# A change to a kernel

A Trainium2 kernel in Tile. Each change is traced through the code before it is run; then its result is given, and at the end why.

## The reference

~~~python
import math
import jax, jax.numpy as jnp
from jax import lax
import numpy as np
D_MODEL = 1024
BATCH = 1
SEQ = 512
DEPTH = 1
HEAD_DIM = 64
SWA_HEADS = 8
SWA_KV_HEADS = 2
SWA_GROUP = SWA_HEADS // SWA_KV_HEADS
WINDOW = 128
DIFF_HEADS = 4
DIFF_VDIM = 2 * HEAD_DIM
BLOCK = 128
D_FF = 2816
CONV_WIDTH = 3
RMS_EPS = 1e-6
NEG_INF = -1e30
SWA_Q = SWA_HEADS * HEAD_DIM
SWA_KV = SWA_KV_HEADS * HEAD_DIM
DIFF_QK = DIFF_HEADS * 2 * HEAD_DIM
DIFF_V = DIFF_HEADS * DIFF_VDIM
IN_COLS = SWA_Q + 2 * SWA_KV + 2 * DIFF_QK + DIFF_V + 2 * D_MODEL
kernel_name = "hybrid_swa_sink_diffattn_alibi_convffn_adaln"
def _rmsnorm(x, g):
    xf = x.astype(jnp.float32)
    y = xf * lax.rsqrt(jnp.mean(xf * xf, axis=-1, keepdims=True) + RMS_EPS)
    return (y * g.astype(jnp.float32)).astype(x.dtype)
def _alibi_slopes(n):
    return jnp.array([2.0 ** (-8.0 * (i + 1) / n) for i in range(n)], dtype=jnp.float32)
def _sliding_window_attention(q, k, v, sinks, slopes):
    b, s, _, d = q.shape
    nb = s // BLOCK
    qb = q.reshape(b, nb, BLOCK, SWA_KV_HEADS, SWA_GROUP, d)
    def with_prev(t):
        tb = t.reshape(b, nb, BLOCK, SWA_KV_HEADS, d)
        prev = jnp.concatenate([jnp.zeros_like(tb[:, :1]), tb[:, :-1]], axis=1)
        return jnp.concatenate([prev, tb], axis=2)
    kb, vb = with_prev(k), with_prev(v)
    scores = jnp.einsum('bnqkgd,bnskd->bnkgqs', qb, kb).astype(jnp.float32) * (d ** -0.5)
    qi = jnp.arange(BLOCK)[:, None]
    kj = jnp.arange(2 * BLOCK)[None, :]
    delta = qi + BLOCK - kj
    key_pos = jnp.arange(nb)[:, None, None] * BLOCK - BLOCK + kj[None]
    valid = (delta >= 0) & (delta < WINDOW) & (key_pos >= 0)
    bias = -slopes[:, :, None, None] * delta.astype(jnp.float32)
    scores = jnp.where(valid[None, :, None, None], scores + bias, NEG_INF)
    sink = jnp.broadcast_to(sinks.astype(jnp.float32).reshape(SWA_KV_HEADS, SWA_GROUP, 1, 1),
                            scores.shape[:-1] + (1,))
    probs = jax.nn.softmax(jnp.concatenate([scores, sink], axis=-1), axis=-1)[..., :-1]
    out = jnp.einsum('bnkgqs,bnskd->bnqkgd', probs.astype(v.dtype), vb)
    return out.reshape(b, s, SWA_HEADS * d)
def _diff_attention(q, k, v, lam, lam_init, subln_g, slopes):
    b, s = q.shape[:2]
    nb = s // BLOCK
    qb = jnp.moveaxis(q.reshape(b, nb, BLOCK, DIFF_HEADS, 2, HEAD_DIM), 1, 0)
    key_pos = jnp.arange(s)
    scale = HEAD_DIM ** -0.5
    def block_fn(args):
        qblk, n = args
        scores = jnp.einsum('bqhmd,bshmd->bhmqs', qblk, k).astype(jnp.float32) * scale
        q_pos = n * BLOCK + jnp.arange(BLOCK)
        delta = q_pos[:, None] - key_pos[None, :]
        scores = scores - slopes[:, None, None, None] * delta.astype(jnp.float32)
        scores = jnp.where(delta >= 0, scores, NEG_INF)
        p = jax.nn.softmax(scores, axis=-1)
        a = p[:, :, 0] - lam * p[:, :, 1]
        return jnp.einsum('bhqs,bshe->bqhe', a.astype(v.dtype), v)
    out = lax.map(block_fn, (qb, jnp.arange(nb)))
    out = jnp.moveaxis(out, 0, 1).reshape(b, s, DIFF_HEADS, DIFF_VDIM)
    out = _rmsnorm(out, subln_g) * (1.0 - lam_init)
    return out.reshape(b, s, DIFF_V)
def _conv_ffn(h, w_up, conv_w, conv_b, w_down):
    u = h @ w_up
    a, g = jnp.split(u, 2, axis=-1)
    s = a.shape[1]
    ap = jnp.pad(a, ((0, 0), (CONV_WIDTH - 1, 0), (0, 0)))
    a = ap[:, 0:s] * conv_w[0] + ap[:, 1:s + 1] * conv_w[1] + ap[:, 2:s + 2] * conv_w[2] + conv_b
    return (jax.nn.gelu(a, approximate=False) * g) @ w_down
def setup_inputs(seed: int = 0) -> dict:
    key = jax.random.key(seed)
    ks = jax.random.split(key, 20)
    nrm = lambda k, shape, s: jax.random.normal(k, shape, jnp.float32) * s
    D = D_MODEL
    return {
        "x": nrm(ks[0], (BATCH, SEQ, D), 1.0),
        "c": nrm(ks[1], (BATCH, D), 1.0),
        "w_ada": nrm(ks[2], (DEPTH, D, 6 * D), 0.5 * D ** -0.5),
        "b_ada": nrm(ks[3], (DEPTH, 6 * D), 0.02),
        "norm1_g": 1.0 + nrm(ks[4], (DEPTH, D), 0.02),
        "w_in": nrm(ks[5], (DEPTH, D, IN_COLS), D ** -0.5),
        "swa_sinks": nrm(ks[6], (DEPTH, SWA_HEADS), 1.0),
        "diff_lambda": nrm(ks[7], (DEPTH, 4, HEAD_DIM), 0.1),
        "diff_subln_g": 1.0 + nrm(ks[8], (DEPTH, DIFF_VDIM), 0.02),
        "w_branch_swa": nrm(ks[9], (DEPTH, SWA_Q, D), SWA_Q ** -0.5),
        "w_branch_diff": nrm(ks[10], (DEPTH, DIFF_V, D), DIFF_V ** -0.5),
        "w_out": nrm(ks[11], (DEPTH, D, D), D ** -0.5),
        "norm2_g": 1.0 + nrm(ks[12], (DEPTH, D), 0.02),
        "w_up": nrm(ks[13], (DEPTH, D, 2 * D_FF), D ** -0.5),
        "conv_w": nrm(ks[14], (DEPTH, CONV_WIDTH, D_FF), CONV_WIDTH ** -0.5),
        "conv_b": nrm(ks[15], (DEPTH, D_FF), 0.02),
        "w_down": nrm(ks[16], (DEPTH, D_FF, D), D_FF ** -0.5),
        "final_g": 1.0 + nrm(ks[17], (D,), 0.02),
    }
def reference(x, c, w_ada, b_ada, norm1_g, w_in, swa_sinks, diff_lambda, diff_subln_g,
              w_branch_swa, w_branch_diff, w_out, norm2_g, w_up, conv_w, conv_b, w_down, final_g):
    b, s, _ = x.shape
    sizes = [SWA_Q, SWA_KV, SWA_KV, DIFF_QK, DIFF_QK, DIFF_V, D_MODEL, D_MODEL]
    points = [int(p) for p in np.cumsum(sizes)[:-1]]
    slopes_swa = _alibi_slopes(SWA_HEADS).reshape(SWA_KV_HEADS, SWA_GROUP)
    slopes_diff = _alibi_slopes(DIFF_HEADS)
    cs = jax.nn.silu(c)
    for l in range(DEPTH):
        mod = cs @ w_ada[l] + b_ada[l]
        shift1, scale1, gate1, shift2, scale2, gate2 = [m[:, None, :] for m in jnp.split(mod, 6, axis=-1)]
        h = _rmsnorm(x, norm1_g[l]) * (1.0 + scale1) + shift1
        proj = h @ w_in[l]
        qa, ka, va, qd, kd, vd, ga, gd = jnp.split(proj, points, axis=-1)
        out_a = _sliding_window_attention(
            qa.reshape(b, s, SWA_HEADS, HEAD_DIM),
            ka.reshape(b, s, SWA_KV_HEADS, HEAD_DIM),
            va.reshape(b, s, SWA_KV_HEADS, HEAD_DIM),
            swa_sinks[l], slopes_swa)
        lam_init = 0.8 - 0.6 * math.exp(-0.3 * l)
        lp = diff_lambda[l].astype(jnp.float32)
        lam = jnp.exp(jnp.sum(lp[0] * lp[1])) - jnp.exp(jnp.sum(lp[2] * lp[3])) + lam_init
        out_d = _diff_attention(
            qd.reshape(b, s, DIFF_HEADS, 2, HEAD_DIM),
            kd.reshape(b, s, DIFF_HEADS, 2, HEAD_DIM),
            vd.reshape(b, s, DIFF_HEADS, DIFF_VDIM),
            lam, lam_init, diff_subln_g[l], slopes_diff)
        merged = (jax.nn.sigmoid(ga) * (out_a @ w_branch_swa[l])
                  + jax.nn.sigmoid(gd) * (out_d @ w_branch_diff[l]))
        x = x + gate1 * (merged @ w_out[l])
        h2 = _rmsnorm(x, norm2_g[l]) * (1.0 + scale2) + shift2
        x = x + gate2 * _conv_ffn(h2, w_up[l], conv_w[l], conv_b[l], w_down[l])
    return _rmsnorm(x, final_g)
_drawn_inputs = setup_inputs
def setup_inputs(seed=0):
    import zlib
    import numpy as np
    out = dict(_drawn_inputs(seed))
    spreads = {}
    factors = {'norm1_g': 8.0,
     'swa_sinks': 100.505,
     'diff_lambda': 3.973,
     'diff_subln_g': 27.309,
     'norm2_g': 8.0,
     'conv_b': 22.233,
     'final_g': 24.826}
    for name, (base, spread) in spreads.items():
        noise = np.random.default_rng([zlib.crc32(name.encode()), seed]).standard_normal(out[name].shape)
        drawn = base * np.exp(spread * noise) if base else spread * noise
        out[name] = __import__('jax').numpy.asarray(drawn.astype(out[name].dtype))
    for name, factor in factors.items():
        out[name] = (out[name] * factor).astype(out[name].dtype)
    return out
~~~

## The kernel

This version passes the check below. Parts that the changes do not touch are left out, as marked.

~~~python
from contextlib import ExitStack
import concourse.bass as bass
import concourse.tile as tile
from concourse import mybir
from concourse.masks import make_identity
from concourse._compat import with_exitstack
F32 = mybir.dt.float32
F32R = mybir.dt.float32r
AF = mybir.ActivationFunctionType
ALU = mybir.AluOpType
PSUM = bass.MemoryType.PSUM
P = 128
D = 1024
S = 512
KT = D // P
NT = S // P
DFF = 2816
FT = DFF // P
EPS = 1e-6
# ... lines 20 to 24 left out
HP = 100000
# ... lines 26 to 31 left out
ROW_LAG = (8, 8, 6, 7)
# ... lines 33 to 36 left out
NCOL = 161
G1COL = NCOL + 16
G2COL = NCOL + 24
# ... lines 40 to 60 left out
):
# ... lines 62 to 64 left out
    def pool(name, bufs=1, space=None, stack=ctx):
        kw = {} if space is None else {"space": space}
        return stack.enter_context(tc.tile_pool(name=name, bufs=bufs, reuse_waits="tile", **kw))
    cpool = pool("const")
# ... lines 69 to 71 left out
    dp = pool("rows", space=bass.MemoryType.DRAM)
    def bank(tag, bufs, shape, name, dt=F32):
# ... lines 74 to 80 left out
    def vbank(name, shape=(P, S)):
        return bank("v", 1, list(shape), name)
    def raw_tile(shape, name):
        return wp.tile(shape, F32, tag="raw", bufs=4, name=name)
    def to_rows(dst, lo, n, name):
        turned = vbank(name, (P, P))
        nc.tensor.transpose(turned, cols[:, lo + n - P : lo + n], ident)
        part = cpool.tile([32, P], F32, tag="part", name=name + "p")
        with tc.high_priority(offset=2 * HP):
            nc.scalar.copy(part, turned[96:])
        d = dp.tile([n, P], F32, name=name + "d")
        nc.gpsimd.dma_start(d, part[32 - n :])
        nc.gpsimd.dma_start(dst, d.rearrange("k q -> (k q)").partition_broadcast(P))
# ... lines 94 to 106 left out
    ident = cpool.tile([P, P], F32, name="ident")
    make_identity(nc, ident)
    ones = cpool.tile([P, P], F32, name="ones")
    nc.gpsimd.memset(ones, 1.0)
    warm = cpool.tile([P, 1], F32, name="warm")
    nc.vector.memset(warm, 0.0)
    nc.scalar.activation(warm, warm, AF.Exp)
    hold = cpool.tile([P, 1], F32, name="hold")
    mhalf = cpool.tile([P, 4], F32, name="mhalf")
    nc.gpsimd.memset(mhalf, -0.5)
    cols = cpool.tile([P, NCOL + 64], F32, name="cols")
    nc.scalar.dma_start(cols[:, :NCOL], columns)
    ccol, bsh, bsc1 = cols[:, 0:8], cols[:, 8:16], cols[:, 16:24]
    blate, n1g, n2g = cols[:, 24:56], cols[:, 56:64], cols[:, 64:72]
    cv, sublnc = cols[:, 72:160], cols[:, 160:161]
    sink = cpool.tile([P, 8], F32, name="sink")
    lamv = cpool.tile([P, 4, 64], F32, name="lamv")
    root_in = [None]
    def rstd_start(ssq, n, d, wpool, plus=None):
        ms = wpool.tile([P, n], F32, tag="rs_a", bufs=3, name="ms")
        if plus is None:
            nc.vector.tensor_scalar(ms, ssq, 1.0 / d, EPS, ALU.mult, ALU.add)
        else:
            root_in[0] = nc.vector.scalar_tensor_tensor(ms, ssq, 1.0 / d, plus, ALU.mult, ALU.add)
        r0 = wpool.tile([P, n], F32, tag="rs_c", bufs=3, name="r0")
        nc.gpsimd.tensor_tensor(r0, ms, mhalf[:, :n], ALU.pow)
        return ms, r0
    def rstd_end(dst, ms, r0, n, wpool):
        t = wpool.tile([P, n], F32, tag="rs_b", bufs=3, name="rt")
        if n == 1:
            nc.vector.scalar_tensor_tensor(t, r0, r0, ms, ALU.mult, ALU.mult)
        else:
            nc.vector.tensor_mul(t, r0, r0)
            nc.vector.tensor_mul(t, t, ms)
        nc.vector.scalar_tensor_tensor(dst, t, -3.0, r0, ALU.add, ALU.mult)
    def root_start(ssq, d, wpool, plus):
        r0 = wpool.tile([P, 1], F32, tag="rs_c", bufs=3, name="r0")
        nc.scalar.activation(r0, ssq, AF.Sqrt, bias=plus, scale=1.0 / d)
        ms = wpool.tile([P, 1], F32, tag="rs_a", bufs=3, name="ms")
        nc.vector.scalar_tensor_tensor(ms, ssq, 1.0 / d, plus, ALU.mult, ALU.add)
        return ms, r0
    def root_end(dst, ms, r0, wpool):
        nc.vector.reciprocal(r0, r0)
        rstd_end(dst, ms, r0, 1, wpool)
    def root_table(behind):
        nc.scalar.activation(warm, behind, AF.Sqrt, scale=0.0)
    def rstd_m2(dst, ssq, n, d, wpool, plus=None):
        rstd_end(dst, *rstd_start(ssq, n, d, wpool, plus), n, wpool)
    def parts_of(n):
        a = big.tile([P, 6, S], F32R, tag=f"h{n}A", name=f"hT{n}A")
        b = big.tile([P, 2, S], F32R, tag=f"h{n}B", name=f"hT{n}B")
        return [a[:, k] for k in range(6)] + [b[:, k] for k in range(2)]
    hTh, hTl = parts_of("h"), parts_of("l")
    p1 = ExitStack()
    pp = pool("p1", stack=p1)
    xT = big.tile([P, KT // 2, 2 * S], F32, tag="qa", name="xT")
    adaw, w0, wts = {}, {}, {}
    def load_ada(k):
        if k % 4 < 2:
            adaw[k] = big.tile([P, 2, D], F32, tag=("outh", "outl")[k % 4], name=f"adaw{k}")
        else:
            adaw[k] = pp.tile([P, 2, D], F32, tag="adaw", bufs=2, name=f"adaw{k}")
        for j in (1, 0):
            src = w_ada_t[(1 - j) * D + k * P : (1 - j) * D + (k + 1) * P, :] if k or j else w_ada_0
            nc.sync.dma_start(adaw[k][:, j], src)
    def load_w0(k):
        w0[k] = raw_tile([P, D], f"w0_{k}")
        nc.sync.dma_start(w0[k], w_first[k])
    def x_of(k):
        return xT[:, k // 2, k % 2 * S : k % 2 * S + S]
    for p in range(KT // 2):
        nc.sync.dma_start(xT[:, p], x_t[p])
    load_ada(0)
    load_w0(0)
    for k in range(1, KT):
        load_ada(k)
        load_w0(k)
    nc.sync.dma_start(sink, swa_sinks[0].partition_broadcast(P))
    nc.sync.dma_start(
        lamv.rearrange("p a b -> p (a b)"), diff_lambda[0].rearrange("a b -> (a b)").partition_broadcast(P)
    )
    acc = [sbank("aka"), sbank("aqa0"), sbank("aqa1"), fbank("av0"), fbank("av1"), vbank("ava"), tbank("av2"), tbank("av3")]
    FEATURES = {0: 0, 5: 1, 1: 2, 2: 3}
    TOKENS = {3: 0, 4: 1, 6: 2, 7: 3}
    man = ExitStack()
    man.enter_context(tc.manual_schedule(engines={nc.vector.engine, nc.scalar.engine, nc.tensor.engine, nc.gpsimd.engine}))
    def keep_warm(n):
        for i in range(n):
            nc.tensor.matmul(acc[5][:, :P], ones, ones, start=True, stop=True)
    qsc = cpool.tile([P, 4], F32, name="qsc")
    for i in range(4):
        nc.gpsimd.memset(qsc[0:64, i : i + 1], 2.0 ** (i - 2))
        nc.gpsimd.memset(qsc[64:128, i : i + 1], 2.0 ** (i + 2))
    dsw = cpool.tile([P, 256], F32, name="dsw")
    nc.gpsimd.iota(dsw, [[1, 256]], base=-128, channel_multiplier=-1, allow_small_or_imprecise_dtypes=True)
    nc.gpsimd.affine_select(dsw, dsw, [[-1, 256]], ALU.is_ge, NEG, base=128, channel_multiplier=1)
    nc.gpsimd.affine_select(dsw, dsw, [[1, 256]], ALU.is_gt, NEG, base=0, channel_multiplier=-1)
    ddf = cpool.tile([P, 512], F32, name="ddf")
    nc.gpsimd.iota(ddf, [[1, 512]], base=-384, channel_multiplier=-1, allow_small_or_imprecise_dtypes=True)
    nc.gpsimd.affine_select(ddf, ddf, [[-1, 512]], ALU.is_ge, NEG, base=384, channel_multiplier=1)
    eps = cpool.tile([P, 1], F32, name="eps")
    nc.gpsimd.memset(eps, EPS)
    keep_warm(10)
    cs = cpool.tile([P, 8], F32, name="cs")
    nc.scalar.activation(cs, ccol, AF.Exp, scale=-1.0)
    nc.vector.tensor_scalar_add(cs, cs, 1.0)
    nc.vector.reciprocal(cs, cs)
    nc.vector.tensor_mul(cs, cs, ccol)
    csb = big.tile([P, D], F32, tag="row", name="csb")
    for hf in range(2):
        for k in range(4):
            nc.tensor.transpose(
                acc[hf][:, k * P : (k + 1) * P], cs[:, 4 * hf + k : 4 * hf + k + 1].to_broadcast([P, P]), ident
            )
    nc.vector.tensor_scalar_add(bsc1, bsc1, 1.0)
    nc.vector.tensor_scalar_mul(n1g, n1g, -0.5)
    nc.vector.tensor_scalar_mul(sublnc, sublnc, -0.5 * (1.0 - LAM_INIT))
    cb = cpool.tile([P, 8], F32, name="cb")
    nc.vector.tensor_mul(cb, bsc1, n1g)
    mods = {k: pp.tile([P, 16], F32, tag="mod", bufs=3, name=f"mod{k}") for k in range(KT)}
    def mod_rows(k, j):
        a = adaw[k][:, j]
        nc.vector.tensor_tensor_reduce(a, a, csb, 1.0, 0.0, ALU.mult, ALU.add, mods[k][:, 2 + j : 3 + j])
    def mod_end(k, sums):
        m = mods[k]
        nc.scalar.activation(m[:, 0:1], sums[0], AF.Identity, bias=cb[:, k : k + 1], scale=n1g[:, k : k + 1])
        nc.scalar.activation(m[:, 1:2], sums[1], AF.Identity, bias=bsh[:, k : k + 1])
    def split_hi(k, sl=slice(0, D)):
        pl, nb = (wp, WB) if k % 2 == 0 else (pp, 2)
        if k not in wts:
            wts[k] = [pl.tile([P, D], F32R, tag=g, bufs=nb, name=f"{g}0{k}") for g in ("whi", "wlo")]
        nc.scalar.copy(wts[k][0][:, sl], w0[k][:, sl])
    def split_lo(k):
        nc.vector.tensor_sub(wts[k][1], w0[k], wts[k][0].bitcast(F32))
    NB = P
    ALL = slice(0, S)
    def head_mod(a0, a1):
        for a in range(a0, a1):
            nc.tensor.matmul(
                acc[3][:, :NB], adaw[0][:, 0, a * P : (a + 1) * P], cs[:, a : a + 1].to_broadcast([P, NB]),
                start=a == 0, stop=a == KT - 1,
            )
    stat = acc[6][:, : NT * NB].rearrange("p (t n) -> p t n", n=NB)
    def sums(p, ts=range(NT)):
        for t in ts:
            nc.tensor.matmul(
                stat[:, t], sqs[p][:, t * P : (t + 1) * P], ones[:, :NB], start=p == 0 and t == 0, stop=True,
                skip_group_check=True,
            )
    sqs = [pp.tile([P, 2 * S], F32, tag="sq", bufs=4, name=f"sq{p}") for p in range(KT // 2)]
    HALVES = (slice(0, S // 2), slice(S // 2, S))
    for p in range(KT // 2):
        for hf in range(2) if p == 3 else (None,):
            sl = ALL if hf is None else HALVES[hf]
            sq, xx = (a.rearrange("p (a s) -> p a s", a=2)[:, :, sl] for a in (sqs[p], xT[:, p]))
            nc.scalar.activation(sq, xx, AF.Square)
            nc.vector.tensor_add(sq[:, 0], sq[:, 0], sq[:, 1])
            sums(p, range(NT) if hf is None else range(2 * hf, 2 * hf + 2))
        if p == 1:
            nc.vector.tensor_copy(csb[:, :S], acc[0])
    root_table(sqs[3][:, 0:1])
    nc.vector.tensor_copy(csb[:, S:], acc[1])
    def shift_half(hf):
        a = adaw[0][:, 1, hf * S : (hf + 1) * S]
        nc.vector.tensor_tensor_reduce(
            a, a, csb[:, hf * S : (hf + 1) * S], 1.0, 0.0, ALU.mult, ALU.add, mods[0][:, 4 + hf : 5 + hf]
        )
    shift_half(0)
    r0 = pp.tile([P, NT], F32, tag="rs_c", bufs=3, name="r0")
    nc.scalar.activation(r0, stat[:, :, 0], AF.Sqrt, bias=eps, scale=1.0 / D)
    ms = pp.tile([P, NT], F32, tag="rs_a", bufs=3, name="ms")
    nc.vector.tensor_scalar(ms, stat[:, :, 0], 1.0 / D, EPS, ALU.mult, ALU.add)
    nc.vector.reciprocal(r0, r0)
    rst = pp.tile([P, NT], F32, name="rst")
    rstd_end(rst, ms, r0, NT, pp)
    m = mods[0]
    shift_half(1)
    nc.vector.scalar_tensor_tensor(m[:, 1:2], m[:, 4:5], m[:, 5:6], bsh[:, 0:1], ALU.add, ALU.add)
    head_mod(0, 7)
    for t in range(NT):
        nc.tensor.transpose(acc[7][:, t * P : (t + 1) * P], rst[:, t : t + 1].to_broadcast([P, P]), ident)
    head_mod(7, KT)
    split_hi(0, slice(S, D))
    split_hi(0, slice(0, S))
    nc.scalar.activation(m[:, 0:1], acc[3][:, 0:1], AF.Identity, bias=cb[:, 0:1], scale=n1g[:, 0:1])
# ... lines 292 to 312 left out
    def mm_k(k, part):
        if k < KT - 1:
            for i in (3, 4, 6, 0, 1, 2, 5, 7) if k < 2 else range(8):
                product(k, i, part)
        elif part == 0:
# ... lines 318 to 350 left out
    va = big.tile([P, NT, P], F32, tag="kvB", name="va")
# ... lines 352 to 359 left out
    def evac(hi, lo, src, scale=None):
# ... lines 361 to 363 left out
        else:
            nc.scalar.activation(hi, src, AF.Copy, scale=scale)
            nc.vector.scalar_tensor_tensor(lo, src, scale, hi.bitcast(F32), ALU.mult, ALU.subtract)
    halves = ((lower, upper), (upper, lower))
    def stack(dst, src, scale, soon=HP, high=True, low=True):
        with tc.high_priority(offset=soon) if soon else ExitStack():
# ... lines 370 to 373 left out
            for j in range(2) if low else ():
                own, other = halves[j]
                nc.vector.scalar_tensor_tensor(
                    dst[other, j], src[own], sc[j], dst[own, j].bitcast(F32), ALU.mult, ALU.subtract
                )
    def double(dst, src, soon):
        with tc.high_priority(offset=soon):
# ... lines 381 to 384 left out
            for j, (own, other) in enumerate(halves):
                (nc.scalar.copy if j or soon == HP else nc.vector.tensor_copy)(dst[other, j], dst[own, j])
# ... lines 387 to 409 left out
    nc.vector.scalar_tensor_tensor(
        qa[upper, 0, 0], acc[1][lower], qsc[lower, 0:1], qa[lower, 0, 0].bitcast(F32), ALU.mult, ALU.subtract
# ... lines 412 to 417 left out
    nc.vector.scalar_tensor_tensor(
        qa[lower, 0, 1], acc[1][upper], qsc[upper, 0:1], qa[upper, 0, 1].bitcast(F32), ALU.mult, ALU.subtract
# ... lines 420 to 426 left out
    def turn_va():
        pv = tbank("pva")
        for t in range(NT):
            nc.tensor.transpose(pv[:, t * P : (t + 1) * P], vaT[:, t * P : (t + 1) * P], ident)
        with tc.high_priority(offset=2 * HP):
            nc.scalar.copy(va.rearrange("p t d -> p (t d)"), pv)
    with tc.issue_after(tiles[KT - 1, 0].ins):
        nsink = cpool.tile([P, 8], F32, name="nsink")
# ... lines 435 to 467 left out
    def after(n, fn):
        later.append([n, fn])
# ... lines 470 to 478 left out
    def swa_scores(i, n0):
        if n0 == 0:
            c = pairs[i] = Pair()
            c.nm, c.lsum, c.es = (
                ap.tile([P, 2, NT], F32, tag=t, bufs=2, name=f"{t}{i}") for t in ("nm", "lsum", "es")
            )
            c.sb = [ap.tile([P, 2, P], F32, tag="st0", bufs=2, name=f"st{i}_0")]
            c.sb += [ap.tile([P, 2, 256], F32, tag="st", bufs=ST, name=f"st{i}_{n}") for n in range(1, NT)]
# ... lines 487 to 496 left out
        for j in range(2):
            for n in (n0, n0 + 1):
                w = P if n == 0 else 2 * P
                with tc.high_priority(offset=HP):
                    h = i + 4 * j
                    c.last = nc.vector.tensor_tensor_reduce(
                        c.sb[n][:, j, :w], sps[j][:, n - n0, :w], dsw[:, 256 - w : 256], -(2.0 ** -(h + 1)),
                        nsink[:, h : h + 1], ALU.add, ALU.min, c.nm[:, j, n : n + 1],
                    )
    def swa_softmax(i):
        with tc.high_priority(offset=HP), ExitStack() as place:
# ... lines 508 to 510 left out
            for j in range(2):
                h = i + 4 * j
                nc.scalar.activation(c.es[:, j], c.nm[:, j], AF.Exp, bias=sink[:, h : h + 1])
                for n in range(NT):
# ... lines 515 to 521 left out
                for n in range(NT):
                    w = P if n == 0 else 2 * P
                    c.end = nc.vector.tensor_scalar_mul(c.sb[n][:, j, :w], c.sb[n][:, j, :w], c.lsum[:, j, n : n + 1])
    def swa_transpose(i, j):
        c = pairs[i]
        pt = ap.tile([P, 1024], F32, tag=("aTh", "aTl")[j], bufs=2, name=f"pT{i}_{j}")
        for b in range(2):
# ... lines 529 to 534 left out
            with tc.high_priority(offset=2 * HP):
                c.copy = c.copies[j] = nc.scalar.copy(pt[:, b * 512 : b * 512 + wb], tp[:, :wb])
        c.pT.append(pt)
    def swa_values(i):
        o = (vbank, sbank)[i % 2](f"oa{i}")
# ... lines 540 to 555 left out
    def add_head(h):
        def q(wts):
            t = heads[h] = ap.tile([P, 6, S], F32R, tag="qk", bufs=2, name=f"qk{h}")
            o = fbank(f"pq{h}")
            yield from steps(o, wts, hT, KT)
            stack(t[:, 0:2], o, 2.0 ** (2 * h - 1), HP if h > 1 else HP // 2)
        def k(wts):
            t = heads[h]
            o = fbank(f"pk{h}")
            yield from steps(o, wts, hT, KT)
            double(t[:, 2:6].rearrange("p (j b) s -> p j b s", b=2), o, HP if h > 1 else HP // 2)
        for run, n in ((q, TILE_QD), (k, TILE_KD)):
            units.append((lambda n=n: load_tile(n + h, f"w{n}_{h}"), run))
    AW = 384
    def diff_scores(*ss):
        ops = []
        for s in ss:
            h, n = divmod(s, NT)
            t = heads[h]
            w = (n + 1) * P
            if n == 0:
                firsts[h] = [sbank(f"sd{h}_{m}", (P, 2, 256)) for m in range(2)]
            sps = [firsts[h][m][:, n, :w] if n < 2 else sbank(f"sd{h}_{n}_{m}")[:, :w] for m in range(2)]
            for m in range(2):
                for b in range(2):
                    nc.tensor.matmul(
                        sps[m], t[:, m, n * P : (n + 1) * P], t[:, 2 + 2 * m + b, :w], start=b == 0, stop=b == 1
                    )
            ops.append((s, sps, w))
        for s, sps, w in ops:
            h, n = divmod(s, NT)
            mx = ap.tile([P, 2], F32, tag="dmx", bufs=3, name=f"dmx{h}_{n}")
            pm = []
            for m in range(2):
                st = ap.tile([P, w], F32, tag="st", bufs=ST, name=f"sd{h}_{n}_{m}")
                with tc.high_priority(offset=HP):
                    nc.vector.tensor_tensor_reduce(
                        st, sps[m], ddf[:, 512 - w : 512], -(2.0 ** (-2 * (h + 1))), 3e38, ALU.add, ALU.min,
                        mx[:, m : m + 1],
                    )
                pm.append(st)
            scored[s] = mx, pm
    def diff_softmax(s):
        with tc.high_priority(offset=HP):
            h, n = divmod(s, NT)
            mx, pm = scored[s]
            if n == 0:
                sums[h] = ap.tile([P, 2, NT], F32, tag="dls", bufs=2, name=f"dls{h}")
            l0, l1 = (sums[h][:, m, n : n + 1] for m in range(2))
            for m in range(2):
                nc.scalar.activation(
                    pm[m], pm[m], AF.Exp, bias=mx[:, m : m + 1], scale=-1.0, accum_out=(l0, l1)[m]
                )
            nc.vector.reciprocal(l1, l1)
            nc.vector.scalar_tensor_tensor(l1, l0, nlam, l1, ALU.mult, ALU.mult)
            end = nc.vector.scalar_tensor_tensor(pm[0], pm[1], l1, pm[0], ALU.mult, ALU.add)
            probs[s] = pm[0]
        return end
    def diff_transpose(s):
        h, n = divmod(s, NT)
        if n == 0:
            aTs[h] = [ap.tile([P, 1664], F32R, tag=g, bufs=2, name=f"{g}{h}") for g in ("aTh", "aTl")]
        tp = tbank(f"td{h}_{n}")
        for k in range(n + 1):
            nc.tensor.transpose(tp[:, k * P : (k + 1) * P], probs[s][:, k * P : (k + 1) * P], ident)
        hi, lo = (a.rearrange("p (b q) -> p b q", q=P)[:, n : 4 * n + 1 : 3] for a in aTs[h])
        with tc.high_priority(offset=HP):
            evac(hi, lo, tp[:, : (n + 1) * P].rearrange("p (k q) -> p k q", q=P))
    emptied, summed = {}, {}
    def diff_values(h):
        aTh, aTl = aTs[h]
        o = vbank(f"od{h}")
        for k in range(NT):
            q0 = k * P
            mm3(
                o[:, q0:], vv[0][:, h, k * P : (k + 1) * P], vv[1][:, h, k * P : (k + 1) * P],
                aTh[:, k * AW + q0 : k * AW + 512], aTl[:, k * AW + q0 : k * AW + 512],
                k == 0, k == NT - 1,
            )
        sq = big.tile([P, S], F32, tag="sq2", name=f"sq{h}")
        of = big.tile([P, S], F32, tag=("kvA", "kvB")[h % 2], name=f"of{h}")
        with tc.high_priority(offset=HP):
# ... lines 638 to 658 stand in the diff
                with ExitStack() as place:
                    for b in recent:
                        place.enter_context(tc.issue_after(b.ins))
                    if not last:
                        place.enter_context(tc.issue_after(summed[h + 1].ins))
                    nc.vector.tensor_mul(of, of, rb)
                with tc.high_priority(offset=HP), ExitStack() as place:
# ... lines 666 to 672 stand in the diff
        behind_dve[:] = [op]
        next(ada)
        behind_dve.clear()
    late_mod = cpool.tile([P, 32], F32, name="late_mod")
    def ada_rows():
        for idx in range(32):
            r = raw_tile([P, D], f"ra{idx}")
            nc.sync.dma_start(r, w_ada_t[2 * D + idx * P : 2 * D + (idx + 1) * P, :])
            with ExitStack() as place:
                place.enter_context(tc.high_priority(offset=HP // 2))
                for b in behind_dve or recent:
                    place.enter_context(tc.issue_after(b.ins))
                nc.vector.tensor_tensor_reduce(r, r, csb, 1.0, 0.0, ALU.mult, ALU.add, late_mod[:, idx : idx + 1])
            yield
    pair_w = {}
    def add_gate_a(j):
        def gate(wts):
            o = fbank(f"pga{j}")
            yield from steps(o, wts, hT, KT)
            with tc.high_priority(offset=HP):
                nc.scalar.activation(ta[:, j], o, AF.Tanh, scale=0.5)
        def load():
            if j % 2 == 0:
                r = raw_tile([P, 4, 2 * P], f"wba{j}")
                for a in range(2):
                    nc.sync.dma_start(
                        r[64 * a : 64 * a + 64],
                        wba[256 * a : 256 * a + 256, j * P : (j + 2) * P].rearrange("(i p) n -> p i n", p=64),
                    )
                pair_w["a"] = split_pair(r, [P, 4, 2 * P], f"wba{j}")
            return pair_w["a"]
        def branch(wts):
            o = fbank(f"pA{j}")
            rhs = [[outa[b][:, k] for k in range(4)] for b in range(2)]
            yield from steps(o, wts, rhs, 4, cl=slice(j % 2 * P, j % 2 * P + P))
            nc.vector.scalar_tensor_tensor(ta[:, j], ta[:, j], 1.0, o, ALU.add, ALU.mult)
        def load_gate():
            with ExitStack() if j else tc.high_priority(offset=HP):
                return load_tile(TILE_GA + j, f"wga{j}")
        units.append((load_gate, gate))
        units.append((load, branch))
    pairs, firsts, scored, probs, aTs, sums = {}, {}, {}, {}, {}, {}
    ada = ada_rows()
    for i in (2, 3):
        add_q(i)
        loaded.append((first_tiles[i - 2], units.pop()[1]))
    add_head(0)
    add_head(1)
    with tc.issue_after(vat_copy.ins):
        fill(SWA_FILL[0])
        swa_scores(0, 0)
        with tc.issue_after(pairs[0].last.ins):
            fill(SWA_FILL[1])
            swa_scores(0, 2)
    with tc.issue_after(pairs[0].last.ins), tc.issue_after(vat_copy.ins):
        with tc.high_priority(offset=HP):
            keep_v(6, (1,))
            keep_v(4, (1,))
        stack(qa[:, 1], acc[2], qsc[:, 1:2], high=False)
        swa_softmax(0)
        keep_v(7, (1,))
        lp = cpool.tile([P, 2, 64], F32, tag="part", name="lp")
        ls = cpool.tile([P, 2], F32, name="ls")
        nlam = cpool.tile([P, 1], F32, name="nlam")
        nc.vector.tensor_mul(lp, lamv[:, 0:4:2], lamv[:, 1:4:2])
        nc.vector.reduce_sum(ls, lp, axis=mybir.AxisListType.X)
        nc.scalar.activation(ls, ls, AF.Exp)
        nc.vector.tensor_sub(nlam, ls[:, 1:2], ls[:, 0:1])
        nc.vector.tensor_scalar_add(nlam, nlam, -LAM_INIT)
        fill(VA_AT)
        turn_va()
        fill(SWA_FILL[2] - VA_AT)
    for i in range(SWA_PAIRS):
        more = i + 1 < SWA_PAIRS
        if more:
            swa_scores(i + 1, 0)
        fill(SWA_FILL[3])
        swa_transpose(i, 0)
        fill(SWA_FILL[4] + i % 2)
        swa_transpose(i, 1)
# ... lines 753 to 773 left out
    for s in range(4 * DIFF_HEADS):
        h, n = divmod(s, NT)
# ... lines 776 to 816 left out
    g1c, g2c = (cols[:, c : c + 8] for c in (G1COL, G2COL))
    nc.vector.tensor_add(g1c, late_mod[:, 0:8], blate[:, 0:8])
    nc.vector.tensor_scalar_mul(g1c, g1c, 0.5)
    after(G1_AT, lambda: to_rows(g1b, G1COL, KT, "g1"))
# ... lines 821 to 827 left out
    def add_merge(j):
# ... lines 829 to 841 left out
        def branch(wts):
# ... lines 843 to 846 left out
            merged.append(nc.vector.scalar_tensor_tensor(td, td, 1.0, o, ALU.add, ALU.mult))
# ... lines 848 to 863 left out
    def brow(dst, src):
        nc.gpsimd.dma_start(dst, src.partition_broadcast(P))
# ... lines 866 to 869 left out
    nc.vector.scalar_tensor_tensor(a2c, a2c, 1.0, n2g, ALU.add, ALU.mult)
    nc.vector.tensor_scalar_mul(a2c, a2c, -0.5)
    g2row = big.tile([P, D], F32, tag="row", name="g2row")
    with tc.manual_schedule(engines={nc.tensor.engine}):
        to_rows(g2row, G2COL, KT, "g2")
    g2b = [g2row[:, hf * S : (hf + 1) * S] for hf in range(2)]
    x1 = big.tile([P, NT, D], F32, tag="qa", name="x1")
    for t in range(NT):
        nc.sync.dma_start(x1[:, t], xd[t * P : (t + 1) * P, :])
    def eight(name):
        return [
# ... lines 881 to 883 left out
            [sbank(name + "6"), vbank(name + "7")],
# ... lines 885 to 890 left out
    def tok_proj(acc, lh, ll, wts, nk, done, half_done=None):
# ... lines 892 to 902 left out
        for k in range(nk - TAIL):
            for t in range(NT):
                step(k, t)
        for t in range(NT):
            for hfs in ((0,), (1,)) if t == NT - 1 else ((0, 1),):
# ... lines 908 to 923 left out
    def add_and_stat(acc, dst, x, wpool, name):
        ss = []
        for hf in range(2):
            sl = slice(hf * S, (hf + 1) * S)
            nc.vector.tensor_add(dst[:, sl], x[:, sl], acc[hf])
            sq = wpool.tile([P, S], F32, tag="sq2", bufs=1, name=f"sq{name}{hf}")
            s1 = wpool.tile([P, 1], F32, tag="ss2", bufs=8, name=f"ss{name}{hf}")
            nc.scalar.activation(sq, dst[:, sl], AF.Square, accum_out=s1)
            if hf == 0:
                nc.vector.tensor_scalar(s1, s1, 1.0 / D, EPS, ALU.mult, ALU.add)
            ss.append(s1)
        rs = wpool.tile([P, 1], F32, tag="rs2", bufs=4, name=f"rs{name}")
        rstd_m2(rs, ss[1], 1, D, wpool, plus=ss[0])
        return rs
# ... lines 938 to 946 left out
    def load_raw(dst, blocks):
        nc.sync.dma_start(dst, upblock(*blocks[0]))
        for blk in blocks[1:]:
            nc.gpsimd.dma_start(dst, upblock(*blk), accum_op=ALU.add)
# ... lines 951 to 1007 left out
    bU1 = [sbank("up4"), vbank("up5")]
# ... lines 1009 to 1038 left out
    def conv_taps(J, u):
        j, a, cc = 2 * J + u, av[J][:, u], grow(2 * J + u)
        nc.vector.scalar_tensor_tensor(cc[:, 1:], a[:, : S - 1], cv[:, 22 + j : 23 + j], cc[:, 1:], ALU.mult, ALU.add)
        nc.vector.scalar_tensor_tensor(cc[:, 2:], a[:, : S - 2], cv[:, j : j + 1], cc[:, 2:], ALU.mult, ALU.add)
# ... lines 1043 to 1048 left out
    def behind(J, name):
# ... lines 1050 to 1055 left out
        for u in range(2):
# ... lines 1057 to 1065 left out
            elif name == "m7":
                nc.vector.scalar_tensor_tensor(g2[:, u], g2[:, u], -1.0, o[u], ALU.mult, ALU.subtract)
            elif name == "p3":
                nc.vector.tensor_add(a[:, u, hi], a[:, u, hi], o[u])
            elif name == "p4":
                nc.vector.scalar_tensor_tensor(cc[:, lo], o[u], -1.0, cc[:, lo], ALU.mult, ALU.mult)
# ... lines 1072 to 1085 left out
    ssq, r2, xns = {}, {}, {}
# ... lines 1087 to 1089 left out
    def square2(t, hfs=(0, 1)):
        for hf in hfs:
            sq = big.tile([P, S], F32, tag="sq2", name=f"sqo{t}{hf}")
            ssq[t, hf] = bp.tile([P, 1], F32, tag="ss2", bufs=8, name=f"sso{t}{hf}")
            nc.scalar.activation(sq, x1[:, t, hf * S : (hf + 1) * S], AF.Square, accum_out=ssq[t, hf])
            if hf == 0:
                nc.vector.tensor_scalar(ssq[t, 0], ssq[t, 0], 1.0 / D, EPS, ALU.mult, ALU.add)
    def norm_a(t):
        r2[t] = root_start(ssq[t, 1], D, bp, ssq[t, 0])
    def norm_b(t):
        rs = bp.tile([P, 1], F32, tag="rs2", bufs=4, name=f"rso{t}")
        root_end(rs, *r2[t], bp)
        xns[t] = xnp[t // 2][:, t % 2]
        return rs
    def norm_c(t, rs):
        nc.vector.tensor_scalar_mul(xns[t], x1[:, t], rs)
    def norm_halves(t, rs):
        nc.vector.tensor_scalar_mul(xns[t][:, :S], x1[:, t, :S], rs)
        nc.scalar.activation(xns[t][:, S:], x1[:, t, S:], AF.Copy, scale=rs)
# ... lines 1109 to 1116 left out
    def mod_one(dst, tp, g, kk, on_vector=False):
        k = 2 * g + kk
        if on_vector:
            nc.vector.tensor_scalar(dst[:, kk], tp[:, kk], a2c[:, k : k + 1], s2c[:, k : k + 1], ALU.mult, ALU.add)
# ... lines 1121 to 1124 left out
    def early(g, part):
        src = (b11, b21)[g // 2][:, ks(g)]
        hi, lo = bh[:, g // 2, ks(g)], bl[:, g // 2, ks(g)]
        if part == "act":
            mod_one(src, tps[g], g, 0)
        elif part == "vec":
            mod_one(src, tps[g], g, 1, True)
        elif part == "hi":
# ... lines 1133 to 1139 left out
    for k in range(KT - TAIL):
        for t in range(NT) if k else (1, 2, 3, 0):
# ... lines 1142 to 1247 left out
    for q in (q0, q1):
        V.scalar_tensor_tensor(t1n[:, q], t1n[:, q], -1.0, b22[:, q], ALU.mult, ALU.subtract)
# ... lines 1250 to 1265 left out
    V.scalar_tensor_tensor(b21, t1n, -1.0, b21, ALU.mult, ALU.subtract)
# ... lines 1267 to 1418 left out
    def square(t, hf):
        sq = big.tile([P, S], F32, tag="sq2", name=f"sqd{t}{hf}")
        s1 = bp.tile([P, 1], F32, tag="ss2", bufs=8, name=f"ssd{t}{hf}")
        nc.scalar.activation(sq, x1[:, t, hf * S : (hf + 1) * S], AF.Square, accum_out=s1)
        parts[t, hf] = s1
    def stat_start(t):
        a, b = parts[t, 0], parts[t, 1]
        nc.vector.tensor_scalar(a, a, 1.0 / D, EPS, ALU.mult, ALU.add)
        parts[t] = root_start(b, D, bp, a)
    def stat_end(t):
        rs = bp.tile([P, 1], F32, tag="rs2", bufs=4, name=f"rsd{t}")
        root_end(rs, *parts[t], bp)
        return rs
# ... lines 1432 to 1435 left out
    def after_pass(name):
# ... lines 1437 to 1450 left out
        elif name == "m7":
# ... lines 1452 to 1455 left out
            for u in two:
                def add(u=u):
                    V.tensor_add(res(2 + u, 1), res(2 + u, 1), e2[:, u])
                    square(2 + u, 1)
                yield add
# ... lines 1461 to 1465 left out
            for u in two:
                def row(u=u):
                    nc.scalar.activation(x1[:, u], x1[:, u], AF.Copy, scale=stat_end(u))
                    nc.sync.dma_start(od[u * P : (u + 1) * P, :], x1[:, u])
                yield row
        elif name == "p3":
# ... lines 1472 to 1475 left out
            for u in two:
                def add(u=u):
                    V.tensor_add(res(u, 1), res(u, 1), e[:, u])
                    square(u, 1)
                yield add
            for u in two:
                yield lambda u=u: V.tensor_mul(res(u, 1), res(u, 1), fgb[:, S:])
        elif name == "p2":
            for u in two:
                yield lambda u=u: V.tensor_mul(m1[:, u], dX[u], gate(0))
            for u in two:
                def add(u=u):
                    V.tensor_add(res(u, 0), res(u, 0), m1[:, u])
                    square(u, 0)
                yield add
# ... lines 1491 to 1496 left out
    def last_square(u, sl=slice(0, S)):
        sq = big.tile([P, S], F32, tag="sq2", name=f"sqe{u}_{sl.start}")
        s1 = bp.tile([P, 1], F32, tag="ss2", bufs=8, name=f"sse{u}_{sl.start}")
        nc.scalar.activation(sq[:, sl], res(2 + u, 0)[:, sl], AF.Square, accum_out=s1)
        return s1
    def partial(s1, plus=EPS):
        nc.vector.tensor_scalar(s1, s1, 1.0 / D, plus, ALU.mult, ALU.add)
        return s1
    def last_final(u, rs, sl=slice(0, S)):
        nc.vector.scalar_tensor_tensor(
            res(2 + u, 0)[:, sl], res(2 + u, 0)[:, sl], rs, fgb[:, :S][:, sl], ALU.mult, ALU.mult
        )
        nc.sync.dma_start(od[(2 + u) * P : (3 + u) * P, :S][:, sl], res(2 + u, 0)[:, sl])
    def last_scale2(u, rs, q, sl=slice(0, S)):
        nc.scalar.activation(res(2 + u, 1)[:, sl], e2[:, u, sl], AF.Copy, scale=rs)
        q.dma_start(od[(2 + u) * P : (3 + u) * P, S:][:, sl], res(2 + u, 1)[:, sl])
    def last_rows(todo):
# ... lines 1514 to 1518 left out
        part = [partial(parts[2 + u, 1]) for u in range(2)]
# ... lines 1520 to 1530 left out
        r0 = root_start(s0, D, bp, part[0])
        rs0 = bp.tile([P, 1], F32, tag="rs2", bufs=4, name="rse0")
        root_end(rs0, *r0, bp)
# ... lines 1534 to 1538 left out
        partial(s1, part[1])
# ... lines 1540 to 1548 left out
    def prepare(i, g):
        name, _, w_of, a_of, add, extra = passes[i]
# ... lines 1551 to 1558 left out
        if add is not None:
            nc.gpsimd.dma_start(w, wblock(g, *add), accum_op=ALU.add)
# ... lines 1561 to 1637 left out
~~~

## The check

Each version is built for the chip and then run in the instruction-level simulator with its race detector on. The run must end, and the outputs must be finite and agree with the reference within bounds. A version can fail by a data race, a semaphore race, a deadlock, NaN or inf, wrong values, a read of memory that it has not written, or a refusal by the build. The simulator fills memory that was never written with NaN and refuses most reads of bytes that still belong to an earlier tile. Tile gives a tile its slot at its first write; tiles of one tag take their slots in the order in which the code first writes them, while other ready work may be reordered; a deadlock over slots is found when the kernel is built. The race detector takes semaphore waits and drains, with what follows from them, as order. Queue order serves between TensorE's matmuls and transposes, except in the row-tile case below; on another engine it does not order a compute instruction's write after an earlier compute instruction's read, whatever the distance. It also counts as data races, when nothing orders them, two engines on one PSUM bank and 32-partition quadrant, reads included; two matmuls from different row tiles of one tiling mode into one bank and quadrant; and two Pool instructions in which different Q7 cores both read or both write the same 16 partitions, the cores being counted from each operand's start partition. A wait on an engine's compute instruction covers its earlier compute instructions. Most reads of SBUF or PSUM bytes last written under another tensor's name are refused, padding included.

## Change 1, to the kernel above

~~~diff
--- before.py
+++ after.py
@@ -638,21 +638,33 @@
             nc.scalar.activation(sq, o, AF.Square)
             emptied[h] = nc.scalar.activation(of, o, AF.Copy, scale=sublnc)
         def stats():
-            pss = vbank(f"pss{h}", (P, NT))
+            pss = vbank(f"pss{h}", (P, P))
             for n in range(NT):
-                nc.tensor.matmul(pss[:, n : n + 1], sq[:, n * P : (n + 1) * P], ones[:, 0:1], start=True, stop=True)
-            rs = cols[:, NCOL + NT * h : NCOL + NT * h + NT]
+                nc.tensor.matmul(
+                    pss[32 * n : 32 * n + 32], ones[:, :32], sq[:, n * P : (n + 1) * P], start=True, stop=True,
+                )
+            row = cpool.tile([P, P], F32, tag="part", name=f"ssrow{h}")
+            with tc.high_priority(offset=HP):
+                summed[h] = nc.vector.tensor_copy(row, pss)
+            back = dp.tile([NT, P], F32, name=f"back{h}")
+            for n in range(NT):
+                nc.gpsimd.dma_start(back[n : n + 1], row[32 * n : 32 * n + 1])
+            ssq = ap.tile([P, NT], F32, tag="rs_a", bufs=3, name=f"ssq{h}")
+            nc.gpsimd.dma_start(ssq, back.rearrange("n q -> q n"))
             l0, e0 = sums[h][:, 0], sums[h][:, 1]
             nc.gpsimd.tensor_tensor(e0, l0, l0, ALU.mult)
-            nc.gpsimd.tensor_scalar_mul(e0, e0, EPS)
-            with tc.high_priority(offset=HP):
-                ms, r0 = rstd_start(pss, NT, P, ap, plus=e0)
-                summed[h] = root_in[0]
-                t = ap.tile([P, NT], F32, tag="rs_b", bufs=3, name="rt")
-                nc.gpsimd.tensor_tensor(t, r0, r0, ALU.mult)
-                nc.gpsimd.tensor_tensor(t, t, ms, ALU.mult)
-                nc.gpsimd.tensor_scalar_add(t, t, -3.0)
-                nc.gpsimd.tensor_tensor(rs, t, r0, ALU.mult)
+            nc.gpsimd.tensor_scalar_mul(e0, e0, EPS * P)
+            nc.gpsimd.tensor_tensor(ssq, ssq, e0, ALU.add)
+            nc.gpsimd.tensor_scalar_mul(ssq, ssq, 1.0 / P)
+            r0 = ap.tile([P, NT], F32, tag="rs_c", bufs=3, name="r0")
+            nc.gpsimd.tensor_tensor(r0, ssq, mhalf, ALU.pow)
+            t = ap.tile([P, NT], F32, tag="rs_b", bufs=3, name="rt")
+            nc.gpsimd.tensor_tensor(t, r0, r0, ALU.mult)
+            nc.gpsimd.tensor_tensor(t, t, ssq, ALU.mult)
+            nc.gpsimd.tensor_scalar_add(t, t, -3.0)
+            nc.gpsimd.tensor_tensor(t, t, r0, ALU.mult)
+            d = dp.tile([NT, P], F32, name=f"rs{h}d")
+            nc.gpsimd.dma_start(d.rearrange("n q -> q n"), t)
             last = h == DIFF_HEADS - 1
             rb = big.tile([P, S], F32, tag="sq2", name="rb3") if last else ap.tile([P, S], F32, tag="rb", name=f"rb{h}")
             def spread():
@@ -666,7 +678,7 @@
                     if not last:
                         place.enter_context(tc.issue_after(emptied[h + 1].ins))
                     split(vv[0][:, h], vv[1][:, h], of)
-            after(ROW_LAG[h], lambda: to_rows(rb, NCOL + NT * h, NT, f"rs{h}"))
+            nc.gpsimd.dma_start(rb, d.rearrange("n q -> (n q)").partition_broadcast(P))
             after(NORM_LAG[h], spread)
         after(STAT_LAG[h], stats)
     def ada_behind(op):
~~~

### Trace

1. The hunks in the diff's order.
 - `pss` grows from (P, NT) to (P, P) on the `v` bank.
 - The four ones-column matmuls become four M=32 matmuls into `pss[32n:32n+32]`.
 - The slice `rs = cols[:, NCOL + NT*h : ...]` goes.
 - `row` (cpool, tag `part`) receives `pss` by VectorE, which now sets `summed[h]`.
 - DRAM tile `back` takes four row DMAs, and `ssq` (ap, tag `rs_a`) is loaded from its transposed view.
 - The root arithmetic runs on Pool in `ssq`, `r0`, `t` (tags `rs_a`, `rs_c`, `rs_b`).
 - DRAM tile `d` takes `t` transposed.
 - In the second hunk, `after(ROW_LAG[h], to_rows(rb, NCOL + NT*h, ...))` becomes a direct broadcast DMA into `rb`.

2. Matmuls. `ones[:, :32]` is [128, 32] and `sq[:, n*P:(n+1)*P]` is [128, 128], so each output is [32, 128]. For n=0 it lands on partitions 0..31, for n=1 on 32..63, for n=3 on 96..127. The Trainium skill's TensorE page lets an output start at 0/32/64/96, its start being the column tile. All four share one row tile (K=128), so the row-tile rule for one bank is not met. `start=True` clears bits per bank and quadrant (the skill's PSUM page), so no call harms another. 128 fp32 columns are 512 bytes of a 2 KiB bank. All 128 partitions are written before `tensor_copy(row, pss)`. This part is sound.

3. Layout. pss[32n+i, q] = sum over p of sq[p, nP+q], the same for every i. `row[32n : 32n+1]` goes to `back[n]`, and the view `n q -> q n` gives ssq[q, n], the layout of `sums[h][:, 0]`. Does the scale agree? The old form was ssq/P + EPS·l0². The new one is (ssq + EPS·P·l0²)/P, which is equal. `mhalf` is [P, 4] and NT is 4. Then t = (r0²·ms − 3)·r0, as before. `d[n, q] = t[q, n]`, and its flattened `(n q)` row matches what `to_rows` produced. Values into `rb` agree.

4. Pool legality. Every Pool compute operand (`ssq`, `l0`, `e0`, `mhalf`, `r0`, `t`) is in SBUF and starts at partition 0, so each Q7 core keeps its own 16 partitions. PSUM is read only by VectorE here. The transposed DRAM views have a strided last dim. The skill's DMA page makes that one descriptor per element: 512 elements. Whether the builder asks for a permission for such views stands in no printed line.

5. Tag `part`, one slot. `lp` is [P, 2, 64], 512 bytes per partition, and `row` is also 512. Row h+1 waits for the four `back` DMAs of row h, which wait for nothing later. Tag `rb`, one slot: the mul in `spread` for h sits behind `summed[h+1]`, so in code order the DMA to rb(h+1) comes before the read of rb(h). Is that a cycle? The DMA waits for mul(h). Mul(h) waits for rb(h) and for the copy into row(h+1), neither of which needs rb(h+1). The printed dependencies give no cycle, subject to the unseen scheduling mode. For h=3, `rb3` takes `sq2` after the matmuls have read sq3, also without a cycle.

6. DRAM order. Four writes of `back` precede the read under one tile name, and `d` is written once and then read by the broadcast. Tile tracks both and waits on completion. No unordered pair shows.

7. The removed writes. `rs = cols[:, NCOL + NT*h : NCOL + NT*h + NT]` with NCOL=161 covered columns 161..164 (h=0), 165..168, 169..172 and 173..176 (h=3). The old last Pool op, `nc.gpsimd.tensor_tensor(rs, t, r0, ALU.mult)`, was their writer. Who reads these columns apart from the four replaced `to_rows` calls? Two callers of `to_rows` remain: G1COL = 177 and G2COL = 185, each with n = KT = 8.

8. `to_rows` reads a full 128-column window: `cols[:, lo + n - P : lo + n]`. For g1 that is 57..184 and for g2 it is 65..192. Both windows contain 161..176. The tile is [P, 225], and its printed load is `nc.scalar.dma_start(cols[:, :NCOL], columns)`, which fills 0..160. The additions to `g1c` write 177..184. After the change no printed line writes 161..176.

9. Can another writer close this? The lines around the allocation of `cols` are printed and hold no memset of the tail. The named slices (`ccol`, `bsh`, `bsc1`, `blate`, `n1g`, `n2g`, `cv`, `sublnc`) all end at or before 161. `a2c` and its kin have left-out definitions. Any columns they use beyond g2 would lie from 193, but that place is not shown. In the passing version the `rs` columns supplied exactly the gap between NCOL and G1COL = NCOL + 16. A writer in omitted lines remains possible but has no support in the printed ones.

10. Does the bad data matter? In g1, columns 161..176 become rows 104..119 of `turned`, then rows 8..23 of `part` through `nc.scalar.copy(part, turned[96:])`. The DMA takes only `part[24:]`, so the gate rows stay right: each transposed column fills its own row. The transpose itself nevertheless reads SBUF bytes that the kernel never wrote, on every schedule. The later discard of the rows does not undo it.

11. Weighing. The new arithmetic, column tiles and slot chains hold on the printed lines. The fault is the g1 transpose (then the g2 one) reading columns 161..176 of `cols`, whose only printed writer was removed. It does not depend on timing. It should be reported as an uninitialised read before any output is compared. The remaining doubts are a hidden initialisation of the tail and a build check on the strided DMAs.

Verdict before the run: it reads memory that it has not written, or goes out of bounds (chance of passing: 10 in 100).

### Result

The version produced NaN or inf.

~~~text
NonfiniteError: g1_2435 has 2048 nan elements, 50%
~~~

## Trying a fix

Steps 8 and 10 found it: `g1_2435` is the `turned` tile of `to_rows`. `turned[96:]` holds 32 x 128 = 4096 elements; unwritten columns 161..176 make 16 NaN rows, 2048 elements, 50%. One memset of that gap serves g1 and g2.

~~~diff
--- before.py
+++ after.py
@@ -117,4 +117,5 @@
     cols = cpool.tile([P, NCOL + 64], F32, name="cols")
     nc.scalar.dma_start(cols[:, :NCOL], columns)
+    nc.vector.memset(cols[:, NCOL:G1COL], 0.0)
     ccol, bsh, bsc1 = cols[:, 0:8], cols[:, 8:16], cols[:, 16:24]
     blate, n1g, n2g = cols[:, 24:56], cols[:, 56:64], cols[:, 64:72]
~~~

The memset writes columns 161..176, and the printed additions write 177..184, so the g1 window 57..184 is full; the g2 window gains the same 16 columns. No tile is added, so space does not grow. The memset touches no byte of the column load. The build already passed and the run reached g1. A later race or wrong value, hidden by the stop at g1, remains the main risk. Chance of passing: 85 in 100.

The patched version passed the check.

The pass confirms that the gap in columns 161..176 was what stopped the run, and that no second fault failed the check; the patched version was not run on a chip. The memset quiets the check: the rows it fills are dropped before any gate, so the used results stay the same. It adds one small VectorE write and takes back no part of the change. The writer of columns 185..192, the end of the g2 window, stands in left-out lines; the pass shows that no other window of the printed `to_rows` calls needs mending.

## Why change 1 failed

The deciding rule is the check's: memory never written holds NaN, and a non-finite value that a ScalarE copy reads, as here from `turned[96:]`, fails the run even where it is dropped later. Before the change the root columns of the four heads happened to fill the gap below `G1COL`. By the Trainium skill's TensorE page (`out = in.T @ identity`, in transpose mode) each row holds its own column, so by the code a chip's gates would be unharmed; that was not run.

The trace in hindsight. The forecast of failure was right, but the verdict named the wrong kind: it said a read of unwritten memory or an access out of bounds, and the result is NaN or inf. Steps 7, 8 and 10 reached the real cause, and step 8's window decided it.

Step 11, "reported as an uninitialised read", is false: the report is a `NonfiniteError` on g1, the transpose's PSUM result.

Steps 5 and 9 rested partly on left-out lines, and step 4 left the strided DRAM views open. The failing result shows that no hidden line initialised the gap. The patched version's pass settles, for the simulator and the build, the strided views, the slot chains on `part` and `rb`, and the column-tiled matmuls.

To carry over. When a change moves a result out of a slice of a shared tile, look for later reads of that tile through wider windows, such as a full 128-column transpose, and check who still writes every column in them, even where the extra rows are thrown away.
